# A change to a kernel

A Trainium2 kernel in Tile. Each change is traced through the code before it is run; then its result is given, and at the end why.

## The inputs

From the reference program:

~~~python
D_MODEL = 1024
BATCH = 1
SEQ = 256
DEPTH = 2
GRID_W = 64
CTX_LEN = 256
N_SUB = 3
N_MOD = 3 * N_SUB
D_FF = 2816
FFN_RES = 0.5
NORM_EPS = 1e-6
CHUNK = 128
D_A = 768
A_GROUPS = 6
A_GROUP_DIM = D_A // A_GROUPS
D_B = D_MODEL - D_A
S5_GROUP = 16
S5_GROUPS = D_B // S5_GROUP
S5_STATE = 64
N_DIR = 2
N_HEADS = 8
N_KV_HEADS = 2
HEAD_DIM = D_MODEL // N_HEADS
Q_PER_KV = N_HEADS // N_KV_HEADS
Q_DIM = N_HEADS * HEAD_DIM
KV_DIM = N_KV_HEADS * HEAD_DIM
ROPE_AXIS_DIM = HEAD_DIM // 2
ROPE_HALF = ROPE_AXIS_DIM // 2
ROPE_THETA = 10000.0
Q_BLOCK = 128
N_EVEN = (DEPTH + 1) // 2
N_ODD = DEPTH // 2
kernel_name = "hybrid_sgu_s5_gqa_prefix_dit_block"
~~~

The reference program's inputs, by name, type and shape:

~~~text
x: float32 [1, 256, 1024]
c: float32 [1, 1024]
ctx: float32 [1, 256, 1024]
c_ctx: float32 [1024]
w_mod: float32 [2, 1024, 9216]
b_mod: float32 [2, 9216]
norm_pre: float32 [2, 3, 1024]
norm_post: float32 [2, 3, 1024]
ffn_w_in: float32 [2, 2, 1024, 5632]
ffn_w_out: float32 [2, 2, 2816, 1024]
ab_w_in: float32 [1, 1024, 1792]
ab_w_out: float32 [1, 1024, 1024]
sgu_norm_g: float32 [1, 768]
sgu_w: float32 [1, 6, 128, 128]
sgu_b: float32 [1, 6, 128]
s5_lam_re: float32 [1, 2, 16, 64]
s5_lam_im: float32 [1, 2, 16, 64]
s5_log_step: float32 [1, 2, 16]
s5_b_re: float32 [1, 2, 16, 64, 16]
s5_b_im: float32 [1, 2, 16, 64, 16]
s5_c_re: float32 [1, 2, 16, 16, 64]
s5_c_im: float32 [1, 2, 16, 16, 64]
s5_d: float32 [1, 256]
s5_glu_w: float32 [1, 256, 256]
s5_glu_b: float32 [1, 256]
attn_w_qkv: float32 [1, 1024, 1536]
attn_w_out: float32 [1, 1024, 1024]
attn_q_norm: float32 [1, 128]
attn_k_norm: float32 [1, 128]
~~~

## The kernel

This version passes the check below. Parts that the changes do not touch are left out, as marked.

~~~python
import math
from contextlib import ExitStack
import numpy as np
import concourse.bacc as bacc
import concourse.bass as bass
import concourse.tile as tile
from concourse import mybir
from concourse.bass_utils import run_bass_kernel_spmd
F32 = mybir.dt.float32
F32R = mybir.dt.float32r
I32 = mybir.dt.int32
BF = mybir.dt.bfloat16
# ... lines 13 to 23 left out
def rev(t):
    st = t.ap[-1][0]
    return bass.AP(tensor=t.tensor, offset=t.offset + 63 * st,
                   ap=[list(x) for x in t.ap[:-1]] + [[64 * st, 2], [-st, 64]])
def two(t):
    return t.rearrange("p (a b) -> p a b", a=2)
class S5Prep:
    def __init__(self, K, pool, dram, small, d_bc):
        self.K, self.pool, self.sm = K, pool, small
        nc = K.nc
        self.dE = dram.tile([8, 128, 512], F32, name="dE")
        self.dP = dram.tile([8, 128, 1280], F32, name="dP")
        self.bc = pool.tile([128, 8, 2, 4, 16], F32, name="s5bc")
        self.d_bc = d_bc
# ... lines 38 to 44 left out
    def exp(self, dst, x):
        nc = self.K.nc
        V = self.K.nc.vector
# ... lines 48 to 50 left out
        V.tensor_scalar(n, xc, LOG2E, MAGIC, op0=ALU.mult, op1=ALU.add)
        V.tensor_scalar(n, n, MAGIC, None, op0=ALU.subtract)
        V.scalar_tensor_tensor(r, n, -LN2_HI, xc, op0=ALU.mult, op1=ALU.add)
        V.scalar_tensor_tensor(r, n, -LN2_LO, r, op0=ALU.mult, op1=ALU.add)
        V.tensor_scalar(self.n2, n, 127.0, None, op0=ALU.add)
        V.tensor_scalar(self.n2, self.n2, 23, None, op0=ALU.logical_shift_left)
        V.tensor_scalar(q, r, 1.0 / math.factorial(8), None, op0=ALU.mult)
        for i in range(7, 0, -1):
            V.scalar_tensor_tensor(q, q, 1.0 / math.factorial(i), r, op0=ALU.add, op1=ALU.mult)
        V.scalar_tensor_tensor(q, q, 1.0, self.n2.bitcast(F32), op0=ALU.add, op1=ALU.mult)
        V.scalar_tensor_tensor(dst, x, -87.0, q, op0=ALU.is_gt, op1=ALU.mult)
        self.nw = m
    def sincos(self, s, c, a):
        V = self.K.nc.vector
        m = self.nw
        n, r, h2, q, p = (self.new() for _ in range(5))
        V.tensor_scalar(n, a, 1.0 / TWO_PI, MAGIC, op0=ALU.mult, op1=ALU.add)
        V.tensor_scalar(n, n, MAGIC, None, op0=ALU.subtract)
        V.scalar_tensor_tensor(r, n, -C1, a, op0=ALU.mult, op1=ALU.add)
        V.scalar_tensor_tensor(r, n, -C2, r, op0=ALU.mult, op1=ALU.add)
        V.scalar_tensor_tensor(r, n, -C3, r, op0=ALU.mult, op1=ALU.add)
        V.tensor_scalar(r, r, 0.5, None, op0=ALU.mult)
        V.tensor_tensor(h2, r, r, op=ALU.mult)
        V.tensor_scalar(q, h2, 1.0 / math.factorial(13), None, op0=ALU.mult)
        V.tensor_scalar(p, h2, -1.0 / math.factorial(14), None, op0=ALU.mult)
        for i in range(12, 1, -2):
            sg = 1.0 if i % 4 == 0 else -1.0
            if i > 2:
                V.scalar_tensor_tensor(q, q, -sg / math.factorial(i - 1), h2, op0=ALU.add, op1=ALU.mult)
            V.scalar_tensor_tensor(p, p, sg / math.factorial(i), h2, op0=ALU.add, op1=ALU.mult)
        V.scalar_tensor_tensor(q, q, 1.0, r, op0=ALU.add, op1=ALU.mult)
        V.tensor_scalar(p, p, 1.0, None, op0=ALU.add)
        V.scalar_tensor_tensor(s, q, 2.0, p, op0=ALU.mult, op1=ALU.mult)
        V.scalar_tensor_tensor(c, q, -2.0, q, op0=ALU.mult, op1=ALU.mult)
        V.tensor_scalar(c, c, 1.0, None, op0=ALU.add)
        self.nw = m
    def cmul(self, ore, oim, are, aim, bre, bim):
        V = self.K.nc.vector
        m = self.nw
        t, u = self.new(), self.new()
        V.tensor_tensor(t, are, bre, op=ALU.mult)
        V.tensor_tensor(u, aim, bim, op=ALU.mult)
        V.tensor_tensor(t, t, u, op=ALU.subtract)
        V.tensor_tensor(u, are, bim, op=ALU.mult)
        V.tensor_tensor(oim, aim, bre, op=ALU.mult)
        V.tensor_tensor(oim, oim, u, op=ALU.add)
        V.tensor_copy(ore, t)
        self.nw = m
    def unit(self, re, im):
        V = self.K.nc.vector
        m = self.nw
        t, u = self.new(), self.new()
        V.tensor_tensor(t, re, re, op=ALU.mult)
        V.tensor_tensor(u, im, im, op=ALU.mult)
        V.tensor_tensor(t, t, u, op=ALU.add)
        V.tensor_scalar(t, t, -0.5, 1.5, op0=ALU.mult, op1=ALU.add)
        V.tensor_tensor(re, re, t, op=ALU.mult)
        V.tensor_tensor(im, im, t, op=ALU.mult)
        self.nw = m
    def small(self, r4):
        V = self.K.nc.vector
        pool = self.pool
        lre, lim, ls = self.sm[:, 0:16], self.sm[:, 16:32], self.sm[:, 32:48]
        dt, er, a, s, c = (self.new() for _ in range(5))
        self.exp(dt, ls)
        V.tensor_tensor(a, lre, dt, op=ALU.mult)
        self.exp(er, a)
        V.tensor_tensor(a, lim, dt, op=ALU.mult)
        self.sincos(s, c, a)
        V.tensor_tensor(r4, er, er, op=ALU.mult)
        V.tensor_tensor(r4, r4, r4, op=ALU.mult)
        LP = pool.tile([128, 2, 8, 2, 5], F32, name="s5lp")
        P = [(self.new(), self.new()) for _ in range(5)]
        V.memset(P[0][0], 1.0)
        V.memset(P[0][1], 0.0)
        V.tensor_tensor(P[1][0], er, c, op=ALU.mult)
        V.tensor_tensor(P[1][1], er, s, op=ALU.mult)
        for m in range(2, 5):
            self.cmul(*P[m], *P[m - 1], *P[1])
        def put(dst, src, i):
            for d in range(2):
                V.tensor_copy(dst[:, :, d, i[d]], src[:, d * 8:d * 8 + 8])
# ... lines 133 to 135 left out
        nre, den, wre, wim, t = (self.new() for _ in range(5))
        V.tensor_scalar(nre, P[1][0], -1.0, None, op0=ALU.add)
        V.tensor_tensor(den, lre, lre, op=ALU.mult)
        V.tensor_tensor(t, lim, lim, op=ALU.mult)
        V.tensor_tensor(den, den, t, op=ALU.add)
        V.reciprocal(den, den)
        V.tensor_tensor(wre, nre, lre, op=ALU.mult)
        V.tensor_tensor(t, P[1][1], lim, op=ALU.mult)
        V.tensor_tensor(wre, wre, t, op=ALU.add)
        V.tensor_tensor(wre, wre, den, op=ALU.mult)
        V.tensor_tensor(wim, P[1][1], lre, op=ALU.mult)
        V.tensor_tensor(t, nre, lim, op=ALU.mult)
        V.tensor_tensor(wim, wim, t, op=ALU.subtract)
        V.tensor_tensor(wim, wim, den, op=ALU.mult)
# ... lines 150 to 159 left out
        for _ in range(2):
            self.cmul(*self.ph, *self.ph, *self.ph)
            self.unit(*self.ph)
    def phasors(self):
        self.steps = [self.ph]
        for k in range(1, 7):
# ... lines 166 to 168 left out
            self.steps.append((br, bi))
    def table(self, d, q0, pool):
        G = self.K.nc.gpsimd
        E = self.E = pool.tile([128, 4, 2, 128], F32, name="s5E", tag="s5big", bufs=1)
        G.memset(E[:, :, 0, 0:1], 1.0)
        G.memset(E[:, :, 1, 0:1], 0.0)
        tmp = pool.tile([128, 2, 4, 64], F32, name="s5Et", tag="s5mid", bufs=1)
        for k in range(7):
            n = 1 << k
            i0 = d * 8 + q0
            b_r, b_i = (z[:, i0:i0 + 4].unsqueeze(2).to_broadcast([128, 4, n]) for z in self.steps[k])
            er, ei = E[:, :, 0, 0:n], E[:, :, 1, 0:n]
            t, u = tmp[:, 0, :, :n], tmp[:, 1, :, :n]
            G.tensor_tensor(t, er, b_r, op=ALU.mult)
            G.tensor_tensor(u, ei, b_i, op=ALU.mult)
            G.tensor_tensor(E[:, :, 0, n:2 * n], t, u, op=ALU.subtract)
            G.tensor_tensor(t, er, b_i, op=ALU.mult)
            G.tensor_tensor(u, ei, b_r, op=ALU.mult)
            G.tensor_tensor(E[:, :, 1, n:2 * n], t, u, op=ALU.add)
# ... lines 188 to 195 stand in the diff
        self.K.nc.gpsimd.memset(self.cz.rearrange("p a b -> p (a b)"), 0.0)
    def pair(self, q, pool):
        K = self.K
        nc = K.nc
        V = nc.vector
        bd, cz = self.bd, self.cz
        B = [self.bc[:, q, :, k, :] for k in range(4)]
        tb = pool.tile([128, 4, 2, 4, 16], F32, name="s5tb")
        tc_ = pool.tile([128, 4, 2, 5, 16], F32, name="s5tc")
        def prod(out, coef, mat, n):
            V.tensor_tensor(out, coef.unsqueeze(3).to_broadcast([128, 2, n, 16]),
                            mat.unsqueeze(2).to_broadcast([128, 2, n, 16]), op=ALU.mult)
# ... lines 208 to 218 left out
        for g in range(2):
            h = slice(64 * g, 64 * g + 64)
            for d in range(2):
                V.tensor_tensor(bd[h, 0, d, :, g, :], tb[h, 0, d], tb[h, 1, d], op=ALU.subtract)
                V.tensor_tensor(bd[h, 1, d, :, g, :], tb[h, 2, d], tb[h, 3, d], op=ALU.add)
                V.tensor_tensor(cd[h, 0, d, :, g, :], tc_[h, 0, d], tc_[h, 1, d], op=ALU.subtract)
                V.scalar_tensor_tensor(cd[h, 1, d, :, g, :], tc_[h, 2, d], -1.0, tc_[h, 3, d],
                                       op0=ALU.mult, op1=ALU.subtract)
    def pair_pe(self, q, pool):
        K = self.K
        nc = K.nc
        V = nc.vector
        bd, cz = self.bd, self.cz
        st = pool.tile([128, 640], F32, name="s5st")
        ps = K.ps("wbt")
        for d in range(2):
            for ri in range(2):
                nc.tensor.transpose(ps[:, (d * 2 + ri) * 128:(d * 2 + ri + 1) * 128],
                                    bd[:, ri, d].rearrange("p a b c -> p (a b c)"), K.ident)
        nc.scalar.activation(st[:, 0:512], ps, AF.Copy)
        pk = K.ps("kall")
# ... lines 240 to 250 left out
        V.scalar_tensor_tensor(T, K.ident, self.sm[:, 48 + q:49 + q], T, op0=ALU.mult, op1=ALU.add)
    def pair_out(self, q):
        nc = self.K.nc
        nc.sync.dma_start(self.dP[q, :, 0:640], self.st)
        nc.sync.dma_start(self.dP[q, :, 640:1280].rearrange("p (r x) -> p r x", r=2), self.cz[:, :, 96:416])
class S5Main:
    def __init__(self, K, pool, dE, dP, r4):
        self.K, self.pool, self.dE, self.dP, self.r4 = K, pool, dE, dP, r4
        nc = K.nc
# ... lines 260 to 262 left out
        for i in range(2):
            h = pool.tile([128, 2, 2, 128], F32, name=f"s5H{i}")
            nc.gpsimd.memset(h[:, :, :, 0:1], 0.0)
            self.H.append(h)
        self.par = {}
    def load(self, q):
        nc = self.K.nc
        w = self.pool.tile([128, 512], F32, name="s5w", bufs=2)
        e = self.pool.tile([128, 2, 2, 128], F32, name="s5e", bufs=2)
        p = self.pool.tile([128, 768], F32, name="s5p", bufs=3)
        nc.sync.dma_start(w, self.dP[q, :, 0:512])
        nc.sync.dma_start(e.rearrange("p a b c -> p (a b c)"), self.dE[q])
        nc.sync.dma_start(p, self.dP[q, :, 512:1280])
        self.par[q] = (w, e, p)
    def fill(self, mt, ps, s=None):
        nc = self.K.nc
        c0, nch = (0, 128) if s is None else (64 * s, 64)
        for qq in range(4):
            for j in range(4):
                src = ps[32 * qq:32 * qq + 32].rearrange("p (c j) -> p j c", j=4)[:, j]
                dst = self.u4[32 * j:32 * j + 32, 4 * mt + qq, c0:c0 + nch]
                nc.scalar.activation(dst, src, AF.Copy)
    def states(self, q):
        K = self.K
        nc = K.nc
        V, G = nc.vector, nc.gpsimd
        w, E, _ = self.par[q]
        u = self.u4[:, q]
        ps = K.ps("s5x")
# ... lines 292 to 302 left out
        for d in range(2):
            P = self.pool.tile([128, 2, 2, 128], F32, name="s5P", bufs=1)
            for k in range(2):
                V.tensor_tensor(P[:, k], X[:, d], E[:, d, k].unsqueeze(1).to_broadcast([128, 2, 128]),
                                op=ALU.mult)
            V.tensor_tensor(Xr[:, d, 0], P[:, 0, 0], P[:, 1, 1], op=ALU.subtract)
            V.tensor_tensor(Xr[:, d, 1], P[:, 0, 1], P[:, 1, 0], op=ALU.add)
            r = self.r4[:, d * 8 + q:d * 8 + q + 1].to_broadcast([128, 128])
            for ri in range(2):
                V.tensor_tensor_scan(Gs[:, d, ri], r, Xr[:, d, ri], 0.0, op0=ALU.mult, op1=ALU.add)
            Q = self.pool.tile([128, 2, 2, 128], F32, name="s5Q", bufs=1)
            for k in range(2):
                G.tensor_tensor(Q[:, k, :, 0:127], Gs[:, d, :, 0:127],
                                E[:, d, k, 0:127].unsqueeze(1).to_broadcast([128, 2, 127]), op=ALU.mult)
            G.tensor_tensor(H[:, d, 0, 1:128], Q[:, 0, 0, 0:127], Q[:, 1, 1, 0:127], op=ALU.add)
            G.tensor_tensor(H[:, d, 1, 1:128], Q[:, 0, 1, 0:127], Q[:, 1, 0, 0:127], op=ALU.subtract)
    def read_out(self, q):
        K = self.K
        nc = K.nc
        p = self.par.pop(q)[2]
        u = self.u4[:, q]
        H = self.H[q % 2]
        o = K.ps("s5yp")[:, 0:128]
# ... lines 326 to 335 left out
def host_s5(inp):
# ... lines 337 to 339 left out
    for i, n in enumerate(("s5_lam_re", "s5_lam_im")):
# ... lines 341 to 344 left out
    bc = np.empty((128, 8, 2, 4, 16), np.float32)
    for i, n in enumerate(("s5_b_re", "s5_b_im")):
        bc[:, :, :, i] = g(n).reshape(2, 8, 2, 64, 16).transpose(2, 3, 1, 0, 4).reshape(128, 8, 2, 16)
    for i, n in enumerate(("s5_c_re", "s5_c_im")):
        bc[:, :, :, 2 + i] = g(n).reshape(2, 8, 2, 16, 64).transpose(2, 4, 1, 0, 3).reshape(128, 8, 2, 16)
    return small, bc.reshape(128, 1024)
D, NT, FF = 1024, 4, 2816
# ... lines 352 to 355 left out
CTX, LAT = 0, 1
# ... lines 357 to 363 left out
class Kern:
    def __init__(self, tc, stack, I, out):
        self.tc, self.nc, self.I, self.out, self.stack = tc, tc.nc, I, out, stack
        self.mod_jobs = []
        self.chunks, self.order, self.next_load = {}, [], 0
    def setup(self):
        nc, tc, es, I = self.nc, self.tc, self.stack, self.I
        enter = es.enter_context
        self.per = enter(tc.tile_pool(name="per", bufs=1))
        self.wp = enter(tc.tile_pool(name="wp", bufs=2))
        self.tmp = enter(tc.tile_pool(name="tmp", bufs=2))
        self.psum = enter(tc.tile_pool(name="psum", bufs=8, space=PSUM))
        self.dram = enter(tc.tile_pool(name="dram", bufs=1, space=bass.MemoryType.DRAM))
        per = self.per
        self.x = per.tile([128, NT, D], F32, name="x")
        self.ccol = per.tile([128, 8, 2], F32, name="ccol")
        self.hhi = per.tile([128, 8, 512], F32R, name="hhi")
        self.hlo = per.tile([128, 8, 512], F32R, name="hlo")
# ... lines 382 to 389 left out
        self.junk_a = per.tile([128, 512], BF, name="junka")
# ... lines 391 to 399 left out
    def load_upto(self, n):
        nc = self.nc
        while self.next_load < min(n, len(self.order)):
            c = self.order[self.next_load]
            raw = self.wp.tile([128, 2048], F32, name="wraw", tag="wraw", bufs=2)
            self.mark_dma = nc.sync.dma_start(raw, self.I["wts"][c]).ins
            hi = self.wp.tile([128, 2048], F32R, name="whi", tag="whi", bufs=3)
            lo = self.wp.tile([128, 2048], F32R, name="wlo", tag="wlo", bufs=3)
            nc.scalar.activation(hi, raw, AF.Copy)
            nc.vector.tensor_tensor(lo, raw, hi.bitcast(F32), op=ALU.subtract)
            self.chunks[self.next_load] = (hi, lo)
            self.next_load += 1
    def chunk(self, ahead=2):
        i = self.used
        self.used += 1
        self.load_upto(i + 1 + ahead)
        return self.chunks.pop(i)
    used = 0
    def mod_queue(self, layer, idxs, streams):
        for idx in idxs:
# ... lines 420 to 425 stand in the diff
            self.mod_due -= 1
            if not self.mod_jobs:
                return
            layer, idx, dt, streams = self.mod_jobs.pop(0)
            t = self.wp.tile([128, D], F32, name="mraw", tag="mraw", bufs=2)
            nc.sync.dma_start(t, self.I["wmod"][layer, idx * 8 + dt])
            for s in streams:
                nc.vector.scalar_tensor_tensor(self.junk_v, t, 1.0, self.cond[:, s], op0=ALU.mult, op1=ALU.mult,
                                               accum_out=self.mod[:, layer, s, idx * 8 + dt:idx * 8 + dt + 1])
                if dt == 7:
                    m = self.mod[:, layer, s, idx * 8:idx * 8 + 8]
                    nc.vector.tensor_tensor(m, m, self.bmod[:, layer, idx * 8:idx * 8 + 8], op=ALU.add)
# ... lines 438 to 444 stand in the diff
        for s in streams:
            nc.vector.scalar_tensor_tensor(self.A[:, s], self.mod[:, layer, s, (3 * j + 1) * 8:(3 * j + 2) * 8], 1.0,
                                           self.gpre[:, layer, j], op0=ALU.add, op1=ALU.mult)
    def gate_rows(self, layer, j, weight, streams):
        nc = self.nc
        self.mods_need(layer, 3 * j + 2)
        gg = {}
        for s in streams:
            col = self.tmp.tile([128, 8], F32, name="ggc")
            nc.vector.scalar_tensor_tensor(col, self.mod[:, layer, s, (3 * j + 2) * 8:(3 * j + 3) * 8], weight,
                                           self.gpost[:, layer, j], op0=ALU.mult, op1=ALU.mult)
            g = self.tmp.tile([128, D], F32, name="gg", tag="gg", bufs=2)
            for h in range(2):
                p = self.ps("ggp")
                for k in range(4):
                    nc.tensor.transpose(p[:, k * 128:(k + 1) * 128],
                                        col[:, 4 * h + k:4 * h + k + 1].to_broadcast([128, 128]), self.ident)
# ... lines 462 to 464 left out
    def rstd(self, ms, n=1):
        nc = self.nc
        nc.gpsimd.tensor_scalar(ms, ms, EPS, None, op0=ALU.add)
        nc.gpsimd.tensor_tensor(ms, ms, self.mh[:, :n], op=ALU.pow)
    def post(self, t, y, gg):
        nc = self.nc
        ss = self.tmp.tile([128, 4], F32, name="ssy", bufs=4)
        for h in range(2):
            nc.scalar.activation(self.junk_a, y[h], AF.Square, scale=1.0 / 32.0, accum_out=ss[:, h:h + 1])
            nc.vector.tensor_tensor(y[h], y[h], gg[:, h * 512:(h + 1) * 512], op=ALU.mult)
        nc.vector.tensor_tensor(ss[:, 2:3], ss[:, 0:1], ss[:, 1:2], op=ALU.add)
        self.rstd(ss[:, 2:3])
        for h in range(2):
            sl = slice(h * 512, (h + 1) * 512)
            nc.vector.scalar_tensor_tensor(self.x[:, t, sl], y[h], ss[:, 2:3], self.x[:, t, sl],
                                           op0=ALU.mult, op1=ALU.add)
    def pre(self, t):
        nc = self.nc
        ss = self.tmp.tile([128, 4], F32, name="ssx", bufs=4)
        for h in range(2):
            nc.scalar.activation(self.junk_a, self.x[:, t, h * 512:(h + 1) * 512], AF.Square, scale=1.0 / 32.0,
                                 accum_out=ss[:, h:h + 1])
        nc.vector.tensor_tensor(ss[:, 2:3], ss[:, 0:1], ss[:, 1:2], op=ALU.add)
        self.rstd(ss[:, 2:3])
        xn = self.tmp.tile([128, D], F32, name="xn", bufs=2)
        nc.vector.tensor_scalar(xn, self.x[:, t], ss[:, 2:3], None, op0=ALU.mult)
        self.xn[t] = xn
    def pre_t(self, toks, layer, j):
        nc = self.nc
        s, nt = toks[0] // 2, len(toks)
        n = 128 * nt
        xn = [self.xn.pop(t) for t in toks]
        per = 512 // n
        for k0 in range(0, 8, per):
            p = self.ps("tp")
            for a in range(per):
                for b in range(nt):
                    nc.tensor.transpose(p[:, a * n + b * 128:a * n + (b + 1) * 128],
# ... lines 503 to 514 stand in the diff
            w1, w2 = hi[:, k, col:col + 128], lo[:, k, col:col + 128]
            nc.tensor.matmul(out, w1, self.hhi[:, k, sl], start=(k == 0), stop=False)
            nc.tensor.matmul(out, w1, self.hlo[:, k, sl], start=False, stop=False)
            nc.tensor.matmul(out, w2, self.hhi[:, k, sl], start=False, stop=(k == 7))
    def mm_a_stat(self, outs, ahi, alo, whi, wlo, first, last):
        nc = self.nc
        for i, o in enumerate(outs):
            nc.tensor.matmul(o, ahi, whi[i], start=first, stop=False)
# ... lines 523 to 529 stand in the diff
            for f in range(2):
                sl = slice(t * 128 - t0 + self.a_off, t * 128 - t0 + self.a_off + 128)
# ... lines 532 to 553 stand in the diff
    def boundary(self, layer, j, weight, streams, nxt):
        gg = self.gate_rows(layer, j, weight, streams)
        if nxt:
            self.scale_cols(*nxt)
        both = len(streams) == 2
        def finish(t, y):
            s = t // 2
            self.post(t, y, gg[s])
            if nxt is None:
                self.nc.sync.dma_start(self.out[(t - 2) * 128:(t - 1) * 128], self.x[:, t])
            elif s in nxt[2]:
                self.pre(t)
                if not both:
                    self.h_wait.append(([t], *nxt[:2]))
                elif t % 2:
                    self.h_wait.append(([t - 1, t], *nxt[:2]))
        return finish
    def h_ready(self):
        if self.h_wait:
            self.pre_t(*self.h_wait.pop(0))
    def ffn(self, layer, which, order, nxt, extra=None):
# ... lines 575 to 577 left out
        c0 = 0 if both else 256 * order[0]
        ntok = 256 * len(order)
        with tc.tile_pool(name="act", bufs=1, reuse_waits="tile") as ap:
            act = ap.tile([128, NF, ntok], F32, name="act")
            def swiglu(f, g, u, sl):
                a = act[:, f, sl.start - c0:sl.stop - c0]
                nc.scalar.activation(a, g, AF.Silu)
                self.mark = nc.vector.tensor_tensor(a, u, a, op=ALU.mult).ins
            def split(f, w, sl):
                n = sl.stop - sl.start
                p = self.ps("gu")
                self.mm_w_stat(p[:, 0:n], *w, 0, sl)
                self.mm_w_stat(p[:, n:2 * n], *w, 128, sl)
                swiglu(f, p[:, 0:n], p[:, n:2 * n], sl)
            def wv(ahead=2):
                return [p.rearrange("p (k n) -> p k n", k=8) for p in self.chunk(ahead)]
            def first():
                n = 256 if both else 128
# ... lines 596 to 609 stand in the diff
                if both:
                    g, u = self.ps("g"), self.ps("u")
                    self.mm_w_stat(g, *w, 0, sl)
                    self.mm_w_stat(u, *w, 128, sl)
                    swiglu(f, g, u, sl)
# ... lines 615 to 621 stand in the diff
                    first()
# ... lines 623 to 629 stand in the diff
                first()
            with tc.tile_pool(name="fb", bufs=2, reuse_waits="tile") as fb:
                while f < NF:
                    rest(f)
                    f += 1
                finish = self.boundary(layer, j, 0.5, sorted(order), nxt)
                def parts(c):
                    hi = fb.tile([128, 2, ntok], F32R, name="ahi")
                    lo = fb.tile([128, 2, ntok], F32R, name="alo")
                    src = act[:, 2 * c:2 * c + 2]
                    nc.scalar.activation(hi, src, AF.Copy)
                    nc.vector.tensor_tensor(lo, src, hi.bitcast(F32), op=ALU.subtract)
                    return hi, lo
                self.out_proj(N_FOUT, parts, [t for s in order for t in (2 * s, 2 * s + 1)], finish)
    def s5_prep(self, pool):
        pr = self.s5 = S5Prep(self, pool, self.dram, self.s5s, self.I["s5b"])
        self.nc.sync.dma_start(self.s5s, self.I["s5s"])
        pr.small(self.r4)
        pr.phasors()
        self.start()
        jobs = {}
        def at(f, job, *a):
# ... lines 652 to 664 stand in the diff
        V = nc.vector
        with tc.tile_pool(name="m0", bufs=1, reuse_waits="tile") as mp:
            S = S5Main(self, mp, self.s5.dE, self.s5.dP, self.r4)
            uT = mp.tile([128, 6, 512], F32, name="uT")
            wsT = mp.tile([128, 6, 128], F32, name="wsT")
            bsB = mp.tile([128, 6, 128], F32, name="bsB")
            sc = mp.tile([128, 8], F32, name="sgc")
            glw = mp.tile([128, 2, 256], F32, name="glw")
            nc.sync.dma_start(wsT.rearrange("p g t -> p (g t)"), I["sguw"])
            nc.sync.dma_start(bsB.rearrange("p g t -> p (g t)"), I["sgub"].to_broadcast([128, 768]))
            nc.sync.dma_start(sc, I["sgc"])
            nc.sync.dma_start(glw.rearrange("p k n -> p (k n)"), I["gluw"])
            def wv(ahead=2):
                return [p.rearrange("p (k n) -> p k n", k=8) for p in self.chunk(ahead)]
# ... lines 679 to 685 left out
            def value(b, w, t):
                if b not in vals:
                    vals[b] = (mp.tile([128, NT, 256], F32, name="vh", bufs=2),
                               mp.tile([128, NT, 2, 2], F32, name="mv", bufs=2),
                               mp.tile([128, 8], F32, name="rsv", bufs=2))
                vh, mv, rs = vals[b]
                o = self.ps("v")[:, 0:256]
                tok = slice(t * 128, t * 128 + 128)
                for k in range(8):
                    a1, a2 = self.hhi[:, k, tok], self.hlo[:, k, tok]
                    nc.tensor.matmul(o, a1, w[0][:, k], start=(k == 0), stop=False)
                    nc.tensor.matmul(o, a1, w[1][:, k], start=False, stop=False)
                    nc.tensor.matmul(o, a2, w[0][:, k], start=False, stop=(k == 7))
                nc.scalar.activation(vh[:, t], o, AF.Gelu_apprx_tanh)
                for g in range(2):
                    st = mp.tile([128, 6], F32, name="bst", bufs=4)
                    V.bn_stats(st, vh[:, t, g * 128:(g + 1) * 128])
                    V.bn_aggr(mv[:, t, g], st)
                if t % 2:
                    r = rs[:, 2 * t - 2:2 * t + 2]
                    V.tensor_copy(r.rearrange("p (t g) -> p t g", g=2), mv[:, t - 1:t + 1, :, 1])
                    self.rstd(r, 4)
                    for i in (t - 1, t):
                        for g in range(2):
                            v = vh[:, i, g * 128:(g + 1) * 128]
                            V.tensor_scalar(v, v, mv[:, i, g, 0:1], rs[:, 2 * i + g:2 * i + g + 1],
                                            op0=ALU.subtract, op1=ALU.mult)
            def mix(b):
                vh = vals.pop(b)[0]
                for g in range(2):
                    gg = 2 * b + g
                    p = self.ps("mix")
                    for t in range(NT):
                        nc.tensor.matmul(p[:, t * 128:(t + 1) * 128], vh[:, t, g * 128:(g + 1) * 128],
                                         wsT[:, gg], start=True, stop=True)
                    V.scalar_tensor_tensor(uT[:, gg].rearrange("p (n t) -> p n t", n=NT),
                                           p.rearrange("p (n t) -> p n t", n=NT), sc[:, gg:gg + 1],
                                           bsB[:, gg].unsqueeze(1).to_broadcast([128, NT, 128]),
                                           op0=ALU.mult, op1=ALU.add)
            def gate(g, w, a):
                p = self.ps("ug")
                self.mm_w_stat(p, *w, 128 * a, slice(0, 512))
                t = mp.tile([128, 512], F32, name="ug", bufs=2)
                nc.scalar.activation(t, p, AF.Gelu_apprx_tanh)
                V.tensor_tensor(uT[:, g], uT[:, g], t, op=ALU.mult)
            def slot(k):
                if 2 <= k < 10:
                    S.read_out(k - 2)
                if k < 8:
                    S.states(k)
# ... lines 736 to 742 stand in the diff
            self.h_ready()
            s5_in(w0, LAT)
            for t in (2, 3):
                value(0, w1, t)
            slot(0)
            k = 1
            for b in (1, 2):
                w = wv()
# ... lines 751 to 757 left out
            for b in range(3):
                w = wv()
# ... lines 760 to 766 left out
            finish = self.boundary(0, 1, 1.0, (CTX, LAT), nxt)
            def put(k, src):
                nc.scalar.activation(self.hhi[:, k], src, AF.Copy)
                V.tensor_tensor(self.hlo[:, k], src, self.hhi[:, k].bitcast(F32), op=ALU.subtract)
            for g in range(3):
                put(g, uT[:, g])
            for m in range(2):
                p = self.ps("glu")
                for k in range(2):
                    nc.tensor.matmul(p, glw[:, k, m * 128:(m + 1) * 128], S.yT[:, k], start=(k == 0), stop=(k == 1))
                yb = mp.tile([128, 512], F32, name="ug", bufs=2)
                nc.scalar.activation(yb, p, AF.Sigmoid, bias=sc[:, 6 + m:7 + m])
                V.tensor_tensor(yb, yb, S.yT[:, m], op=ALU.mult)
                put(6 + m, yb)
# ... lines 781 to 787 stand in the diff
        scale = 128 ** -0.5
        with tc.tile_pool(name="m1", bufs=1, reuse_waits="tile") as mp:
            rope = mp.tile([128, 2, 2, 128], F32, name="rope")
            nc.sync.dma_start(rope.rearrange("p a b c -> p (a b c)"), I["rope"])
            gB = mp.tile([128, 2, 128], F32, name="gB")
            nc.sync.dma_start(gB.rearrange("p a b -> p (a b)"), I["qkg"].to_broadcast([128, 256]))
            tab = mp.tile([128, 2, 2, 2, 128], F32, name="tab")
            for i in range(2):
                for t in range(2):
                    nc.gpsimd.tensor_tensor(tab[:, i, t, 0], rope[:, t, 0], gB[:, i], op=ALU.mult)
                    r = [z.rearrange("p (a h c) -> p a h c", a=2, h=2) for z in
                         (tab[:, i, t, 1], rope[:, t, 1], gB[:, i])]
                    for h in range(2):
                        nc.gpsimd.tensor_tensor(r[0][:, :, h], r[1][:, :, h], r[2][:, :, 1 - h], op=ALU.mult)
# ... lines 802 to 818 stand in the diff
                x5 = src.rearrange("p n (a h c) -> p n a h c", a=2, h=2)
# ... lines 820 to 830 stand in the diff
                    k = 2 * c + f
                    sl = slice(t * 128, t * 128 + 128)
                    self.mm_a_stat(qp[t], self.hhi[:, k, sl], self.hlo[:, k, sl],
                                   *[[p[:, f, h * 512:(h + 1) * 512] for h in range(2)] for p in w],
# ... lines 835 to 854 stand in the diff
                pt = pt.rearrange("p (h t) -> p h t", h=4)
                sl = (slice(None), slice(4 * h2, 4 * h2 + 4), slice((t - 2) * 128, (t - 1) * 128))
# ... lines 857 to 877 stand in the diff
                n = kn.pop(t)
                tok = slice(t * 128, t * 128 + 128)
                pt = self.ps("kt")
                for h in range(2):
                    nc.tensor.transpose(pt[:, h * 128:(h + 1) * 128], n[:, h], self.ident)
# ... lines 883 to 889 stand in the diff
            kv_mm(3)
            q_t(3, 0)
            k_t(2)
# ... lines 893 to 899 stand in the diff
            probs, PTs = {}, {}
            def scores(h):
                kv = h // 4
                for t in range(2):
                    p = self.ps("s")
                    q1, q2 = (z[:, h, t * 128:(t + 1) * 128] for z in qT)
                    nc.tensor.matmul(p, q1, kT[0][:, kv], start=True, stop=False)
                    nc.tensor.matmul(p, q1, kT[1][:, kv], start=False, stop=False)
# ... lines 908 to 916 stand in the diff
            def probs_t(h):
                PT = [mp.tile([128, NT, 256], F32R, name=f"PT{i}", bufs=2) for i in range(2)]
                for t in range(2):
                    pr = probs.pop((h, t))
                    pt = self.ps("pt")
                    for c in range(4):
                        nc.tensor.transpose(pt[:, c * 128:(c + 1) * 128], pr[:, c * 128:(c + 1) * 128], self.ident)
                    pt = pt.rearrange("p (c t) -> p c t", c=4)
                    sl = slice(t * 128, (t + 1) * 128)
                    nc.scalar.activation(PT[0][:, :, sl], pt, AF.Copy)
                    V.tensor_tensor(PT[1][:, :, sl], pt, PT[0][:, :, sl].bitcast(F32), op=ALU.subtract)
                PTs[h] = PT
            def attend(h):
                kv = h // 4
                PT = PTs.pop(h)
# ... lines 932 to 937 left out
                nc.scalar.activation(self.hhi[:, h, 256:512], o, AF.Copy)
                V.tensor_tensor(self.hlo[:, h, 256:512], o, self.hhi[:, h, 256:512].bitcast(F32), op=ALU.subtract)
# ... lines 940 to 947 left out
            self.out_proj(4, lambda c: (self.hhi[:, 2 * c:2 * c + 2], self.hlo[:, 2 * c:2 * c + 2]),
                          (2, 3), finish)
            self.a_off = 0
    def build(self):
        nc, I = self.nc, self.I
        self.setup()
        both = (CTX, LAT)
        for i in range(4):
            self.need(list(range(i * CH_FFN, (i + 1) * CH_FFN)))
            if i == 0:
                self.need(list(range(CH_ABIN, CH_QKV)))
            if i == 2:
                self.need(list(range(CH_QKV, N_CH)))
        self.xn, self.h_wait = {}, []
        with self.tc.manual_schedule(engines={mybir.EngineType.PE, mybir.EngineType.Pool}):
            self.mod_rate = 2
            self.ffn(0, 0, both, (0, 1, both), extra=self.s5_prep)
            self.mod_rate = 1.5
# ... lines 966 to 970 left out
    def start(self):
        nc, I = self.nc, self.I
        both = (CTX, LAT)
        nc.sync.dma_start(self.ccol.rearrange("p k s -> p (k s)"), I["ccol"])
        for i in range(2):
            nc.sync.dma_start(self.cond[:, i], I["c"][i:i + 1].to_broadcast([128, D]))
        nc.sync.dma_start(self.cols, I["cols"])
        nc.sync.dma_start(self.ident, I["ident"])
        nc.scalar.activation(self.ccol, self.ccol, AF.Silu)
        for i in range(2):
            nc.scalar.activation(self.cond[:, i], self.cond[:, i], AF.Silu)
        self.mod_queue(0, (0,), both)
        rows = [self.ps("sc"), self.ps("sc")]
# ... lines 984 to 990 stand in the diff
                    nc.tensor.matmul(rows[h][0:2], self.ccol[:, k], w[:, a * 1024 + h * 512:a * 1024 + (h + 1) * 512],
                                     start=(k == 0), stop=(k == 7))
            nc.sync.dma_start(self.x[:, c], I["x"][c * 128:(c + 1) * 128])
        self.load_upto(1)
        for t in (0, 1):
            self.pre(t)
        r = self.tmp.tile([128, D], F32, name="scr", tag="gg", bufs=2)
# ... lines 998 to 1002 left out
        for s in both:
            nc.vector.tensor_tensor(self.mod[:, 0, s, 8:16], p[:, s:16:2], self.bmod[:, 0, 8:16], op=ALU.add)
# ... lines 1005 to 1008 left out
        self.h_wait.append(([0, 1], 0, 0))
# ... lines 1010 to 1012 left out
        self.h_wait.append(([2, 3], 0, 0))
def host(inp):
# ... lines 1015 to 1019 left out
    for i in range(4):
        w1, w2 = f["ffn_w_in"][i // 2, i % 2], f["ffn_w_out"][i // 2, i % 2]
        for n in range(NF):
            put(i * CH_FFN + n, w1, range(8), np.r_[n * 128:n * 128 + 128, FF + n * 128:FF + n * 128 + 128])
        for n in range(NF // 2):
            put(i * CH_FFN + NF + n, w2, range(2 * n, 2 * n + 2), slice(None))
    w = f["ab_w_in"][0]
    for n, c in enumerate((1536, 768, 1024, 1280, 0, 256, 512)):
# ... lines 1028 to 1054 left out
    ss = np.stack([-sin, sin], axis=2).reshape(2, 128, 1, 128)
    d["rope"] = np.concatenate([cc, ss], axis=2).transpose(1, 0, 2, 3).reshape(128, 512).astype(np.float32)
    d["qkg"] = np.concatenate([f["attn_q_norm"][0], f["attn_k_norm"][0]])[None]
    return {k: A(v) for k, v in d.items()}
def kernel(**inputs):
    arrays = host(inputs)
    nc = bacc.Bacc("TRN2", target_bir_lowering=False, num_devices=1, dynamic_dma_scratch_size=1024)
    I = {k: nc.dram_tensor(k, v.shape, mybir.dt.from_np(v.dtype), kind="ExternalInput").ap()
# ... lines 1063 to 1068 left out
~~~

## The check

Each version is built for the chip and then run in the instruction-level simulator with its race detector on. The run must end, and the outputs must be finite and agree with the reference within bounds. A version can fail by a data race, a semaphore race, a deadlock, NaN or inf, wrong values, a read of memory that it has not written, or a refusal by the build. The simulator fills memory that was never written with NaN and refuses most reads of bytes that still belong to an earlier tile. Tile gives a tile its slot at its first write; tiles of one tag take their slots in the order in which the code first writes them, while other ready work may be reordered; a deadlock over slots is found when the kernel is built.

## Change 1, to the kernel above

~~~diff
--- before.py
+++ after.py
@@ -188,8 +188,9 @@
     def table_out(self, d, q0):
         self.K.nc.sync.dma_start(self.dE[q0:q0 + 4, :, d * 256:(d + 1) * 256].rearrange("q p x -> p q x"),
                                  self.E.rearrange("p q r s -> p q (r s)"))
+    def load(self):
+        self.K.nc.sync.dma_start(self.bc.rearrange("p a b c d -> p (a b c d)"), self.d_bc)
     def zero(self, pool):
-        self.K.nc.sync.dma_start(self.bc.rearrange("p a b c d -> p (a b c d)"), self.d_bc)
         self.bd = pool.tile([128, 2, 2, 4, 2, 16], F32, name="s5bd", tag="s5mid", bufs=1)
         self.cz = pool.tile([128, 2, 512], F32, name="s5cz", tag="s5big", bufs=1)
         self.K.nc.gpsimd.memset(self.bd.rearrange("p a b c d e -> p (a b c d e)"), 0.0)
@@ -420,6 +421,9 @@
             for dt in range(8):
                 self.mod_jobs.append((layer, idx, dt, streams))
     def mods(self, n):
+        with self.tc.issue_after(self.mark):
+            self.mods_now(n)
+    def mods_now(self, n):
         nc = self.nc
         self.mod_due += n
         while self.mod_due >= 1:
@@ -438,7 +442,7 @@
     def mods_need(self, layer, idx):
         while self.mod_jobs and self.mod_jobs[0][:2] <= (layer, idx):
             self.mod_due = 0
-            self.mods(1)
+            self.mods_now(1)
     def scale_cols(self, layer, j, streams):
         nc = self.nc
         self.mods_need(layer, 3 * j + 1)
@@ -503,12 +507,13 @@
                                         xn[b][:, (k0 + a) * 128:(k0 + a + 1) * 128], self.ident)
             for a in range(per):
                 k = k0 + a
-                h32 = self.tmp.tile([128, 256], F32, name="h32", bufs=2)[:, :n]
+                h32 = self.tmp.tile([128, 256], F32, name="h32", bufs=3)[:, :n]
                 sl = (slice(None), k, slice(toks[0] * 128, toks[0] * 128 + n))
                 nc.scalar.activation(h32, p[:, a * n:(a + 1) * n], AF.Identity, scale=self.A[:, s, k:k + 1],
                                      bias=self.mod[:, layer, s, 24 * j + k:24 * j + k + 1])
                 nc.vector.tensor_copy(self.hhi[sl], h32)
-                nc.gpsimd.tensor_tensor(self.hlo[sl], h32, self.hhi[sl].bitcast(F32), op=ALU.subtract)
+                eng = nc.vector if k % 2 else nc.gpsimd
+                eng.tensor_tensor(self.hlo[sl], h32, self.hhi[sl].bitcast(F32), op=ALU.subtract)
     def mm_w_stat(self, out, hi, lo, col, sl):
         nc = self.nc
         for k in range(8):
@@ -523,7 +528,7 @@
             nc.tensor.matmul(o, ahi, wlo[i], start=False, stop=False)
         for i, o in enumerate(outs):
             nc.tensor.matmul(o, alo, whi[i], start=False, stop=last)
-    def out_proj(self, n_chunks, parts, toks, finish, tail=2):
+    def out_proj(self, n_chunks, parts, toks, finish, tail=3):
         y = {t: [self.ps("y"), self.ps("y")] for t in toks}
         t0 = min(toks) * 128
         def do(c, w, a, t):
@@ -532,22 +537,30 @@
                 halves = [[p[:, f, h * 512:(h + 1) * 512] for h in range(2)] for p in w]
                 self.mm_a_stat(y[t], a[0][:, f, sl], a[1][:, f, sl], *halves,
                                first=(c == 0 and f == 0), last=(c == n_chunks - 1 and f == 1))
-        held = []
+        n0 = n_chunks - tail
+        held = {}
         for c in range(n_chunks):
-            w = [p.rearrange("p (f d) -> p f d", f=2) for p in self.chunk(1 if c >= n_chunks - tail else 2)]
+            w = [p.rearrange("p (f d) -> p f d", f=2) for p in self.chunk(min(2, n_chunks - 1 - c))]
             a = parts(c)
-            if c < n_chunks - tail:
+            if c < n0:
                 for t in toks:
                     do(c, w, a, t)
                 self.mods(self.mod_rate)
             else:
-                held.append((c, w, a))
-        for i, t in enumerate(toks):
-            for n, h in enumerate(held):
-                do(*h, t)
-                if i == 3 and n == 0:
+                held[c] = (c, w, a)
+        for i, t in enumerate(toks[:2]):
+            for c in range(n0, n_chunks):
+                do(*held[c], t)
+            finish(t, y[t])
+        for c in range(n0, n_chunks):
+            for t in toks[2:]:
+                do(*held[c], t)
+                if c == n_chunks - 1:
+                    finish(t, y[t])
+            if toks[2:] and c < n_chunks - 1:
+                self.load_upto(self.used + 1 + c - n0)
+                if c == n_chunks - 2:
                     self.h_ready()
-            finish(t, y[t])
     a_off = 0
     mod_rate = 1.5
     mod_due = 0
@@ -596,14 +609,16 @@
                 c = c0
                 if not both:
                     self.h_ready()
-                w = [wv(1), wv(1)]
+                w = [wv(0), wv(0)]
                 for i in range(2):
                     if i:
                         self.h_ready()
-                    for f in range(2):
+                    for f in range(3):
+                        if f == len(w):
+                            w.append(wv(0))
                         split(f, w[f], slice(c, c + n))
                     c += n
-                self.mods(2 * self.mod_rate)
+                self.mods(3 * self.mod_rate)
             def rest(f):
                 w = wv()
                 sl = slice(c0, c0 + ntok)
@@ -615,7 +630,7 @@
                 else:
                     split(f, w, sl)
                 self.mods(self.mod_rate)
-            f = 2
+            f = 3
             if extra:
                 with tc.tile_pool(name="extra", bufs=1, reuse_waits="tile") as ep:
                     jobs = extra(ep)
@@ -623,7 +638,7 @@
                     while f in jobs or f < max(jobs):
                         rest(f)
                         with tc.issue_after(self.mark), tc.issue_after(self.mark_dma):
-                            for job, a in sorted(jobs.get(f, []), key=lambda j: j[0].__name__ == "pair"):
+                            for job, a in sorted(jobs.get(f, []), key=lambda j: j[0].__name__ in ("pair", "table", "zero")):
                                 job(*a)
                         f += 1
             else:
@@ -652,13 +667,14 @@
             jobs.setdefault(f, []).append((job, a))
         for i in range(4):
             d, q0 = i // 2, 4 * (i % 2)
-            at(2 + i, pr.table, d, q0, pool)
-            at(4 + i, pr.table_out, d, q0)
-        at(8, pr.zero, pool)
+            at(3 + 2 * i, pr.table, d, q0, pool)
+            at(5 + 2 * i, pr.table_out, d, q0)
+        at(3, pr.load)
+        at(11, pr.zero, pool)
         for q in range(8):
-            at(9 + 3 * q // 2, pr.pair, q, pool)
-            at(10 + 3 * q // 2, pr.pair_pe, q, pool)
-            at(10 + 3 * q // 2, pr.pair_out, q)
+            at(12 + q, pr.pair, q, pool)
+            at(13 + q, pr.pair_pe, q, pool)
+            at(13 + q, pr.pair_out, q)
         return jobs
     def mixer0(self, nxt):
         nc, tc, I = self.nc, self.tc, self.I
@@ -736,7 +752,7 @@
                     if k < 7:
                         S.load(k + 1)
             S.load(0)
-            w0, w1 = wv(1), wv(1)
+            w0, w1 = wv(0), wv(1)
             s5_in(w0, CTX)
             for t in (0, 1):
                 value(0, w1, t)
@@ -781,7 +797,7 @@
             for g in range(3, 6):
                 put(g, uT[:, g])
             self.out_proj(4, lambda c: (self.hhi[:, 2 * c:2 * c + 2], self.hlo[:, 2 * c:2 * c + 2]),
-                          range(NT), finish)
+                          list(range(NT)), finish)
     def mixer1(self, nxt):
         nc, tc, I = self.nc, self.tc, self.I
         V = nc.vector
@@ -802,17 +818,19 @@
             kT = [mp.tile([128, 2, 512], F32R, name=f"kT{i}") for i in range(2)]
             qT = [mp.tile([128, 8, 256], F32R, name=f"qT{i}") for i in range(2)]
             vv = [mp.tile([128, NT, 256], F32R, name=f"v{i}") for i in range(2)]
+            def squares(ss, p, n):
+                for h in range(n):
+                    nc.scalar.activation(self.junk_a[:, :128], p[:, h * 128:(h + 1) * 128], AF.Square,
+                                         scale=128 ** -0.5, accum_out=ss[:, h:h + 1])
             def normed(name, p, n):
                 o = mp.tile([128, 4, 128], F32, name=name, tag="w2", bufs=7)[:, :n]
                 ss = mp.tile([128, 4], F32, name="ssh", bufs=3)
-                for h in range(n):
-                    nc.scalar.activation(self.junk_a[:, :128], p[:, h * 128:(h + 1) * 128], AF.Square,
-                                         scale=128 ** -0.5, accum_out=ss[:, h:h + 1])
+                squares(ss, p, n)
                 self.rstd(ss[:, :n], n)
                 V.tensor_tensor(o, p.rearrange("p (h d) -> p h d", h=n),
                                 ss[:, :n].unsqueeze(2).to_broadcast([128, n, 128]), op=ALU.mult)
                 return o
-            def roped(src, i, t, n):
+            def roped(out, src, i, t, n):
                 a = mp.tile([128, 4, 128], F32, name="ra", tag="w2", bufs=7)[:, :n]
                 b = mp.tile([128, 4, 128], F32, name="rb", tag="w2", bufs=7)[:, :n]
                 V.tensor_tensor(a, src, tab[:, i, t, 0].unsqueeze(1).to_broadcast([128, n, 128]), op=ALU.mult)
@@ -820,11 +838,9 @@
                 b5 = b.rearrange("p n (a h c) -> p n a h c", a=2, h=2)
                 s4 = tab[:, i, t, 1].rearrange("p (a h c) -> p a h c", a=2, h=2)
                 for h in range(2):
-                    for ax in range(2):
-                        V.tensor_tensor(b5[:, :, ax, h], x5[:, :, ax, 1 - h],
-                                        s4[:, ax, h].unsqueeze(1).to_broadcast([128, n, 32]), op=ALU.mult)
-                V.tensor_tensor(src, a, b, op=ALU.add)
-                return src
+                    V.tensor_tensor(b5[:, :, :, h], x5[:, :, :, 1 - h],
+                                    s4[:, :, h].unsqueeze(1).to_broadcast([128, n, 2, 32]), op=ALU.mult)
+                V.tensor_tensor(out, a, b, op=ALU.add)
             qp = {t: [self.ps("q"), self.ps("q")] for t in (2, 3)}
             def q_part(c, w, t):
                 for f in range(2):
@@ -835,20 +851,25 @@
                                    first=(k == 0), last=(k == 7))
             def q_chunk(ahead=2):
                 return [p.rearrange("p (f d) -> p f d", f=2) for p in self.chunk(ahead)]
+            rq = mp.tile([128, 2, 8], F32, name="rq")
             for c in range(2):
                 w = q_chunk()
                 for t in (2, 3):
                     q_part(c, w, t)
-            w = [q_chunk(1), q_chunk(1)]
+            w = [q_chunk(1), q_chunk(0)]
             qn = {}
             for t in (2, 3):
                 for c in range(2):
                     q_part(2 + c, w[c], t)
                 for h2 in range(2):
-                    qn[t, h2] = normed("qn", qp[t][h2], 4)
+                    q = qn[t, h2] = mp.tile([128, 4, 128], F32, name="qn", tag="w2", bufs=7)
+                    roped(q, qp[t][h2].rearrange("p (h d) -> p h d", h=4), 0, t - 2, 4)
+                    squares(rq[:, t - 2, 4 * h2:4 * h2 + 4], qp[t][h2], 4)
+                self.rstd(rq[:, t - 2], 8)
+                nc.gpsimd.tensor_scalar(rq[:, t - 2], rq[:, t - 2], scale, None, op0=ALU.mult)
             self.h_ready()
             def q_t(t, h2):
-                r = roped(qn.pop((t, h2)), 0, t - 2, 4)
+                r = qn.pop((t, h2))
                 pt = self.ps("qt")
                 for h in range(4):
                     nc.tensor.transpose(pt[:, h * 128:(h + 1) * 128], r[:, h], self.ident)
@@ -857,21 +878,22 @@
                 nc.scalar.activation(qT[0][sl], pt, AF.Copy)
                 V.tensor_tensor(qT[1][sl], pt, qT[0][sl].bitcast(F32), op=ALU.subtract)
             kn = {}
-            def kv_mm(t):
+            def kv_mm(t, parts=((0, 512),)):
                 p = self.ps("kv")
                 tok = slice(t * 128, t * 128 + 128)
-                for k in range(8):
-                    a1, a2 = self.hhi[:, k, tok], self.hlo[:, k, tok]
-                    w1, w2 = w[k // 4][0][:, k % 4], w[k // 4][1][:, k % 4]
-                    nc.tensor.matmul(p, a1, w1, start=(k == 0), stop=False)
-                    nc.tensor.matmul(p, a1, w2, start=False, stop=False)
-                    nc.tensor.matmul(p, a2, w1, start=False, stop=(k == 7))
-                n = normed("kn", p[:, 0:256], 2)
-                if t >= 2:
-                    n = roped(n, 1, t - 2, 2)
-                else:
-                    V.tensor_tensor(n, n, gB[:, 1].unsqueeze(1).to_broadcast([128, 2, 128]), op=ALU.mult)
-                kn[t] = n
+                for c0, c1 in parts:
+                    for k in range(8):
+                        a1, a2 = self.hhi[:, k, tok], self.hlo[:, k, tok]
+                        w1, w2 = w[k // 4][0][:, k % 4, c0:c1], w[k // 4][1][:, k % 4, c0:c1]
+                        nc.tensor.matmul(p[:, c0:c1], a1, w1, start=(k == 0), stop=False)
+                        nc.tensor.matmul(p[:, c0:c1], a1, w2, start=False, stop=False)
+                        nc.tensor.matmul(p[:, c0:c1], a2, w1, start=False, stop=(k == 7))
+                    if c0 == 0:
+                        n = kn[t] = normed("kn", p[:, 0:256], 2)
+                        if t >= 2:
+                            roped(n, n, 1, t - 2, 2)
+                        else:
+                            V.tensor_tensor(n, n, gB[:, 1].unsqueeze(1).to_broadcast([128, 2, 128]), op=ALU.mult)
                 nc.scalar.activation(vv[0][:, t], p[:, 256:512], AF.Copy)
                 V.tensor_tensor(vv[1][:, t], p[:, 256:512], vv[0][:, t].bitcast(F32), op=ALU.subtract)
             def k_t(t):
@@ -883,7 +905,7 @@
                 pt = pt[:, 0:256].rearrange("p (h t) -> p h t", h=2)
                 nc.scalar.activation(kT[0][:, :, tok], pt, AF.Copy)
                 V.tensor_tensor(kT[1][:, :, tok], pt, kT[0][:, :, tok].bitcast(F32), op=ALU.subtract)
-            w = [[p.rearrange("p (k n) -> p k n", k=4) for p in self.chunk(1)] for _ in range(2)]
+            w = [[p.rearrange("p (k n) -> p k n", k=4) for p in self.chunk(a)] for a in (1, 0)]
             kv_mm(2)
             q_t(2, 0)
             q_t(2, 1)
@@ -893,7 +915,7 @@
             kv_mm(0)
             q_t(3, 1)
             k_t(3)
-            kv_mm(1)
+            kv_mm(1, ((0, 256), (256, 512)))
             k_t(0)
             finish = self.boundary(1, 1, 1.0, (LAT,), nxt)
             k_t(1)
@@ -908,9 +930,9 @@
                     nc.tensor.matmul(p, q2, kT[0][:, kv], start=False, stop=True)
                     mx = mp.tile([128, 4], F32, name="mx", bufs=4)
                     V.tensor_reduce(mx[:, 0:1], p, axis=mybir.AxisListType.X, op=ALU.max)
-                    V.tensor_scalar(mx[:, 1:2], mx[:, 0:1], -scale, None, op0=ALU.mult)
+                    V.tensor_scalar(mx[:, 1:2], mx[:, 0:1], rq[:, t, h:h + 1], -1.0, op0=ALU.mult, op1=ALU.mult)
                     pr = mp.tile([128, 4, 128], F32, name="pr", tag="w2", bufs=7).rearrange("p a b -> p (a b)")
-                    nc.scalar.activation(pr, p, AF.Exp, bias=mx[:, 1:2], scale=scale, accum_out=mx[:, 2:3])
+                    nc.scalar.activation(pr, p, AF.Exp, bias=mx[:, 1:2], scale=rq[:, t, h:h + 1], accum_out=mx[:, 2:3])
                     V.reciprocal(mx[:, 3:4], mx[:, 2:3])
                     nc.gpsimd.tensor_scalar(pr, pr, mx[:, 3:4], None, op0=ALU.mult)
                     probs[h, t] = pr
@@ -984,7 +1006,7 @@
         for c in range(4):
             w = self.wp.tile([128, 2048], F32, name="wraw", tag="wraw", bufs=2)
             nc.sync.dma_start(w, I["wsc"][c])
-            self.mods(2)
+            self.mods_now(2)
             for a in range(2):
                 k = 2 * c + a
                 for h in range(2):
~~~

### Trace

1. The diff in order.
- `S5Prep.load` is split from `zero`: the DMA into `bc`.
- `mods` wraps `mods_now` in `issue_after(self.mark)`; `mods_need` and `start` call `mods_now`.
- `pre_t`: `h32` bufs 2 to 3; odd k puts the `hlo` subtract on Vector.
- `out_proj`: tail 2 to 3, `held` becomes a dict, new token order, lookahead and `load_upto`. It touches tags `whi`, `wlo`, `wraw`, the 8 PSUM slots, and whatever `parts` returns.
- `first`: three chunks instead of two; `f = 3`.
- Extra jobs: sort key and job times change (`s5big`, `s5mid`).
- `mixer0`: `wv(0), wv(1)`, and `list(range(NT))`.
- `mixer1`: `squares`, `roped(out, ...)`, new tile `rq`, rope before the norm, `kv_mm` in parts, lookaheads, and the softmax scale from `rq`.

2. S5 jobs. The tables are at f = 3, 5, 7, 9 and table_out at 5, 7, 9, 11. At f = 5 the list holds table_out(0) and table(1). The key is True for `table`, so `table_out` is traced first and reads `self.E` of table 0 before `table` replaces it. At f = 11 table_out(3) precedes `zero`, which takes the one `s5big` slot. Pairs run at 12..19 and pair_pe/pair_out at 13..20. At f = 13 the order is pair_pe(0), pair_out(0), pair(1), so `bd` and `cz` are read before they are rewritten. `while f in jobs or f < max(jobs)` includes 20. `pr.load` at 3 writes `bc` before its read in `pair` at 12. This closes.

3. Is `self.mark` set before the first `mods`? `start` uses `mods_now`. The first `mods` stands after the splits in `first`, and `swiglu` has set `self.mark` there. The edge points at an earlier Vector instruction, so it forms no cycle by itself.

4. Weight slots in `first`. `whi` has bufs=3. `wv(0)` three times holds three chunks, and with lookahead 0 no fourth is requested before the six splits are traced. `rest(3)` then asks for chunks 3, 4 and 5, whose slots come from chunks 0, 1 and 2, all read earlier in the TensorE order. This closes.

5. `pre_t`: three `h32` slots of 1 KiB; the Vector subtract writes F32R from F32 inputs, the same form as in `load_upto`. Both operands are in SBUF over all 128 partitions. This closes.

6. `out_proj` weights in the FFN. The loop needs n_chunks = N_FOUT. `host` puts `NF // 2` w2 chunks, with FF = 2816 = 22 * 128, so NF = 22 and the count is 11. Then n0 = 8. Chunk 8 is taken with ahead min(2, 2) = 2 (loads through 10), chunk 9 with 1, chunk 10 with 0. Three weight chunks (8, 9, 10) are held in three slots, and none beyond is loaded. After the chunk 8 matmuls for toks[2:], `load_upto(used + 1)` asks for one more, which reuses chunk 8's slot; chunk 9 does likewise with used + 2. This closes for `whi` and `wlo`.

7. PSUM in `out_proj`: with four tokens `y` takes all 8 slots. `h_ready` runs at c = 9 in the last loop, after `finish(0)` and `finish(1)` have been traced, so four `y` banks can be released. This closes.

8. The activation operands of the held chunks. Are there three slots for them? `held[c] = (c, w, a)` keeps `a = parts(c)` for c = 8, 9, 10. In the FFN, `parts` makes `hi = fb.tile([128, 2, ntok], F32R, name="ahi")` and `lo = fb.tile(..., name="alo")`, with no bufs of their own. The pool is `tc.tile_pool(name="fb", bufs=2, reuse_waits="tile")`, and no hunk alters it. So each tag has two slots.

9. By hand for the first FFN, toks = 0, 1, 2, 3. Chunks 0..7 are traced with all their matmuls directly after `parts(c)`, so tiles alternate between slots 0 and 1 and each is released in turn. ahi(8) takes slot 0 and ahi(9) takes slot 1. ahi(10) needs slot 0, which is free only when every reader of ahi(8) is done.
- TensorE order after that: do(8, 0), do(9, 0), do(10, 0), do(8, 1), do(9, 1), do(10, 1), then do(8, 2), do(8, 3), and so on.
- do(10, 0) reads ahi(10).
- ahi(10) is written by `nc.scalar.activation(hi, src, AF.Copy)` once slot 0 is released.
- The release waits for do(8, 1), do(8, 2) and do(8, 3), all behind do(10, 0).

10. Could the scheduler move do(8, 1) ahead of do(10, 0)? `build` runs the body under `manual_schedule(engines={PE, Pool})`, and the first `self.ffn` call stands inside it, so TensorE keeps the written order. The Trainium skill's TensorE page lets only LDWEIGHTS be pulled ahead; matmuls stay in program order, so the hardware offers no way round either. The cycle is closed: the write of ahi(10) waits for readers of ahi(8), which wait behind do(10, 0), which waits for ahi(10). The same holds for `alo`, and for a two-token FFN through do(8, 3).

11. Did the old order avoid this? With tail = 2, chunk 8 was finished for all tokens before the tail, and only 9 and 10 were held, which is exactly two slots. The difference is the one added held chunk. In the mixers `parts` returns slices of `hhi`/`hlo` without slots, and n_chunks = 4 gives n0 = 1, so those calls do not meet it.

12. `mixer1`. Rotating before the norm needs the per-row rstd to commute with the rope: it is one scalar per token and head, and `gB` is inside `tab`, so the product is unchanged. `rq[:, t-2]` holds mean squares, then rstd over 8 columns, then times `scale` on Pool; the exponent is scale*rq*(p - max), with rq positive, so the maximum stays the maximum. `self.mh[:, :8]` needs a width of at least 8; its declaration is left out. `roped` reads q straight from PSUM with one PSUM input per instruction, which is legal. `roped(n, n, ...)` writes `out` only in the final add of `a` and `b`.

13. `kv_mm(1, ((0, 256), (256, 512)))`: the second group's `start` matmul clears written bits over the whole bank. The first group has already stopped and its data stays, so nothing later accumulates there. It shares the bank with reads by `normed`, which Tile orders. This closes.

14. Weighing. The `fb` cycle is structural and occurs on every schedule, in the first FFN, and a deadlock over slots is found when the kernel is built, before any simulation. The unseen width of `mh` is only possible. The forecast is that the build reports a deadlock on the third held `ahi`/`alo` tile.

Verdict before the run: it deadlocks (chance of passing: 3 in 100).

### Result

The version deadlocked.

~~~text
DeadlockException: Deadlock detected!
Tile ggc_6969 (needed by I-6970, InstTensorScalarPtr from kernel.py::458) is waiting for a slot of tag 'ggc' (without tag= or offset=, a tile's tag is its name) of pool 'tmp' (bufs=2); all of that tag's slots are held by ggc_4931, ggc_4946.
Tile ahi_3356 (needed by I-3358, InstActivation from kernel.py::655) is waiting for a slot of tag 'ahi' (without tag= or offset=, a tile's tag is its name) of pool 'fb' (bufs=2); all of that tag's slots are held by ahi_3348, ahi_3352.
Tile whi_3494 (needed by I-3496, InstActivation from kernel.py::409) is waiting for a slot of tag 'whi' (without tag= or offset=, a tile's tag is its name) of pool 'wp' (bufs=3); all of that tag's slots are held by whi_3212, whi_3278, whi_3344.
Tile wraw_3666 (needed by I-3667, InstDMACopy from kernel.py::406) is waiting for a slot of tag 'wraw' (without tag= or offset=, a tile's tag is its name) of pool 'wp' (bufs=2); all of that tag's slots are held by wraw_3492, wraw_3522.
Tile mraw_5720 (needed by I-5721, InstDMACopy from kernel.py::435) is waiting for a slot of tag 'mraw' (without tag= or offset=, a tile's tag is its name) of pool 'wp' (bufs=2); all of that tag's slots are held by mraw_5712, mraw_5716.
If the tiles on a line above must be live at the same time, raise bufs= for their tag or give some of them another tag.
  line 1087, in kernel: with tile.TileContext(nc) as tc, ExitStack() as stack:
~~~

## Trying a fix

Steps 8 to 10 found this fault. The message's second `Tile` line confirms it: `ahi_3356`, in pool `fb` with bufs=2, waits on `ahi_3348` and `ahi_3352`. This repair gives both `ahi` and `alo` three slots, since `tail=3` holds three operand pairs.

~~~diff
--- before.py
+++ after.py
@@ -650,6 +650,6 @@
                 finish = self.boundary(layer, j, 0.5, sorted(order), nxt)
                 def parts(c):
-                    hi = fb.tile([128, 2, ntok], F32R, name="ahi")
-                    lo = fb.tile([128, 2, ntok], F32R, name="alo")
+                    hi = fb.tile([128, 2, ntok], F32R, name="ahi", bufs=3)
+                    lo = fb.tile([128, 2, ntok], F32R, name="alo", bufs=3)
                     src = act[:, 2 * c:2 * c + 2]
                     nc.scalar.activation(hi, src, AF.Copy)
~~~

Chunks 8, 9 and 10 get one slot each, so no write waits on a reader queued behind it. The two tags grow from 16 to 24 KiB per partition; with `act` at 44 KiB that is 68 KiB, below the 69 KiB of the large printed `m1` tiles in the same enclosing pools. The extra 1 KiB of `h32` and the unseen width of `mh` remain risks, as does a second fault hidden by the deadlock. Chance of passing: 80 in 100.

The patched version passed the check.

The pass confirms that three slots each for `ahi` and `alo` close the wait, and that these tiles and the third `h32` fit. The patched version was not run on a chip. The patch cures the fault and keeps `tail=3` whole. It gives up 8 KiB per partition in `fb` during a four-token FFN and adds no order.

## Why change 1 failed

A later tile of a tag can be written only once some slot of the tag is free. If the tile in every slot still has a reader that is ordered behind an instruction that needs the later tile, no slot can ever be freed and the build deadlocks. The rule comes from Tile's slots by first write and from TensorE's written order. Before the change, `tail=2` kept only chunks 9 and 10 in `held`, which matched the two slots of each tag in `fb`.

On a chip. The build stops while the instructions are being ordered, so no program exists and nothing reaches a chip.

The trace in hindsight. Steps 8 to 10 decided it, and step 11 told why the earlier order passed.

Step 12 is false in "the exponent is scale*rq*(p - max)": `rq` has already been multiplied by `scale`, so it is `rq`*(p - max).

Step 10 rested on what `manual_schedule` does, which no printed line defines; the message agrees with it. Step 12 left the width of `self.mh` open because its declaration is left out. The patched version keeps `self.rstd(rq[:, t - 2], 8)`, so its pass settles that doubt. It also clears, for this check, the job order, the weight slots, the softmax scaling and the split `kv_mm`, though none of them was tested alone.

To carry over. When a change raises how many loop iterations are held before their matmuls are issued, count the live tiles of every tag that an iteration takes, the tiles made inside a callback such as `parts` included, against that tag's `bufs`.
